# A change to a kernel

A Trainium2 kernel in raw Bass. Each change is traced through the code before it is run; then its result is given, and at the end why.

## The inputs

From the reference program:

~~~python
D_MODEL = 1024
BATCH = 1
SEQ = 512
DEPTH = 2
P_DIM = 256
D_FF = 2816
ML_HEADS = 4
ML_QK_DIM = 64
ML_V_DIM = 128
ML_CHUNK = 64
SW_Q_HEADS = 8
SW_KV_HEADS = 2
SW_HEAD_DIM = 64
WINDOW = 128
REL_BUCKETS = 32
REL_MAX_DIST = 128
EPS = 1e-6
ML_QK_W = ML_HEADS * ML_QK_DIM
ML_V_W = ML_HEADS * ML_V_DIM
SW_Q_W = SW_Q_HEADS * SW_HEAD_DIM
SW_KV_W = SW_KV_HEADS * SW_HEAD_DIM
SPLITS = (ML_QK_W, ML_QK_W, ML_V_W, ML_V_W, ML_HEADS, ML_HEADS, SW_Q_W, SW_KV_W, SW_KV_W, D_MODEL, D_MODEL)
D_IN = 2 * ML_QK_W + 2 * ML_V_W + 2 * ML_HEADS + SW_Q_W + 2 * SW_KV_W + 2 * D_MODEL
CHUNK = 128
D_MIX = D_MODEL
GMLP_HEADS = 4
GMLP_HEAD_DIM = 64
GMLP_W = GMLP_HEADS * GMLP_HEAD_DIM
SSD_HEADS = 6
SSD_HEAD_DIM = 64
SSD_W = SSD_HEADS * SSD_HEAD_DIM
SSD_GROUPS = 2
SSD_STATE = 64
SSD_CONV = 4
SSD_XBC = SSD_W + 2 * SSD_GROUPS * SSD_STATE
MLA_HEADS = 6
MLA_NOPE = 64
MLA_ROPE = 32
MLA_V = 64
MLA_W = MLA_HEADS * MLA_V
MLA_Q_RANK = 384
MLA_KV_RANK = 256
ROPE_BASE = 10000.0
def setup_inputs(seed=0):
    out = dict(first_inputs(seed))
    for name, value in second_inputs(seed + 1).items():
        if name != "x":
            out[name + "_2"] = value
    return out
def setup_inputs(seed=0):
    import zlib
    import numpy as np
    out = dict(_drawn_inputs(seed))
    spreads = {}
    factors = {'b_igate': 64.0,
     'q_norm': 6.9,
     'k_norm': 5.016,
     'sinks': 8.0,
     'ple_norm': 3.348,
     'norm_mix_g_2': 3.145,
     'gmlp_v_norm_g_2': 8.0,
     'gmlp_b_s_2': 8.0,
     'ssd_conv_b_2': 3.773,
     'ssd_norm_g_2': 18.49,
     'mla_q_norm_g_2': 8.0,
     'mla_kv_norm_g_2': 8.0,
     'norm_mlp_g_2': 2.956,
     'final_norm_g_2': 7.833,
     'ssd_d_2': 8.0}
    for name, (base, spread) in spreads.items():
        noise = np.random.default_rng([zlib.crc32(name.encode()), seed]).standard_normal(out[name].shape)
        drawn = base * np.exp(spread * noise) if base else spread * noise
        out[name] = __import__('jax').numpy.asarray(drawn.astype(out[name].dtype))
    for name, factor in factors.items():
        out[name] = (out[name] * factor).astype(out[name].dtype)
    return out
~~~

## The kernel

This version passes the check below. Parts that the changes do not touch are left out, as marked.

~~~python
from contextlib import ExitStack
import concourse.bass as bass
from concourse import mybir
F32 = mybir.dt.float32
F32R = mybir.dt.float32r
ALU = mybir.AluOpType
ACT = mybir.ActivationFunctionType
AX = mybir.AxisListType
P = 128
S = 512
D = 1024
KT = D // P
NT = S // P
# ... lines 14 to 31 left out
MLA_D = 96
# ... lines 33 to 51 left out
C_IDENT, C_ROT, C_DUP0, C_DUP1, C_MQS, C_MSQ, C_TRI, C_BACK = [P * n for n in range(8)]
C_SEL = C_ROT + MLA_D
CONSTS = 8 * P
TOEP = 384
TOEP_REP = P // SW_H
class Block1:
    base_slab, slabs, base_tile, tiles = 0, B1_SLABS, 0, B1_TILES
    norms, base_norm = 4, 0
class Block2:
    base_slab, slabs = 2 * B1_SLABS, B2_SLABS
    base_tile, tiles = 2 * B1_TILES, B2_TILES
    norms, base_norm = 2, 8
class Last:
    norms, base_norm = 0, 12
def at(layer, per_layer, const, i=None, step=0):
    e = const if layer is None else layer * per_layer + const
    return e if i is None else e + i * step
def program(nc, a):
    ctx = ExitStack()
    with ctx:
        cursor = [16512]
        def place(name, shape, dt=F32, offset=None):
            size = 4
            for n in shape[1:]:
                size *= n
            if offset is None:
                offset = cursor[0]
                cursor[0] += (size + 31) // 32 * 32
            return nc.alloc_sbuf_tensor_at(name, shape, dt, offset=offset)
        def sem(name):
            return ctx.enter_context(nc.semaphore(name))
        par2 = place("par2", [P, R2])
        p2 = place("p2", [P, 2 * R2 + KT])
        first_gains = place("first_gains", [P, 5 * KT])
        small = place("small", [P, 64])
        g_first = small[:, 48:48 + KT]
        d_skip_now = place("d_skip_now", [P, 3])
# ... lines 89 to 95 stand in the diff
        cursor[0] = 9 * 2048
        x_sb = place("x_sb", [P, KT, S])
        xh = place("xh", [P, KT, S], F32R)
        xl = place("xl", [P, KT, S], F32R)
        raw = [place(f"raw{n}", [P, SLAB]) for n in range(RAW_SLOTS)]
        wh = [place(f"wh{n}", [P, SLAB], F32R) for n in range(SPLIT_SLOTS)]
        wl = [place(f"wl{n}", [P, SLAB], F32R) for n in range(SPLIT_SLOTS)]
        tmp_all = place("tmp_all", [P, 4, S])
        tmp = [tmp_all[:, n, :] for n in range(4)]
        rstd = place("rstd", [P, S])
        acc = place("acc", [P, S])
        var = place("var", [P, S])
        const = place("const", [P, CONSTS])
        ones = place("ones", [P, P])
        union = cursor[0]
        gate_h = place("gate_h", [P, KT, 8], F32R)
        gate_l = place("gate_l", [P, KT, 8], F32R)
        gate_raw = place("gate_raw", [P, KT, 8])
        sel4 = place("sel4", [ML_H, P])
        a_col = place("a_col", [P, NT, SSD_H], offset=union + 1024)
        dt_col = place("dt_col", [P, NT, SSD_H], offset=union + 1024 + 96)
        c_col = place("c_col", [P, NT, ML_H])
        assert cursor[0] <= 63 * 2048 and union + 1280 <= cursor[0]
        cursor[0] = 63 * 2048
        bias_at = cursor[0]
        bias = place("bias", [P, SW_H, 2 * P])
        rope = place("rope", [MLA_D, 2, S], offset=bias_at)
        region = cursor[0]
        assert region % 2048 == 0
        def at_kb(name, kb, shape, dt=F32):
            return place(name, shape, dt, offset=region + int(kb * 1024))
        hh = at_kb("hh", 0, [P, FT, S], F32R)
# ... lines 128 to 135 left out
        toep = place("toep", [P, TOEP], offset=bias_at)
# ... lines 137 to 141 left out
        sv_tok = at_kb("sv_tok", 36, [P, NT, P])
        kk = at_kb("kk", 38, [P, SW_KV, S])
        num_sb = at_kb("num_sb", 50, [P, ML_H, S])
        hbl = at_kb("hbl", 50, [P, 4, S], F32R)
        ml_w = at_kb("ml_w", 58, [P, 1280])
        ml_p = at_kb("ml_p", 63, [P, 1280])
        neg_m = at_kb("neg_m", 76, [P, S])
        neg_md = at_kb("neg_md", 78, [P, S])
        gate = [at_kb(f"gate{n}", kb, [P, S])
                for n, kb in enumerate((80, 82, 84, 86, 44, 46, 48, 42, 58, 60, 62, 64, 66))] + tmp[0:3]
        ml_rows = [at_kb(f"ml_row{n}", 68 + 2 * n, [ML_H, S]) for n in range(4)]
        ml_rows += [at_kb(f"ml_row{4 + n}", 58 + 2 * n, [ML_H, S]) for n in range(5)]
        qk_sq = at_kb("qk_sq", 58, [P, 5, S])
        lg = at_kb("lg", 68, [P, 2, SW_G, 2 * P])
        pt_sb = at_kb("pt_sb", 76, [P, 2, SW_G, P])
        mh = at_kb("mh", 24, [P, KT, S], F32R)
        ml = at_kb("ml", 0, [P, KT, S], F32R)
        gate_sg = at_kb("gate_sg", 0, [P, KT, S])
        p_tok = at_kb("p_tok", 16, [P, NT, 2 * P])
        pth = at_kb("pth", 20, [P, 2, S], F32R)
        ptl = at_kb("ptl", 24, [P, 2, S], F32R)
        proj2 = at_kb("proj2", 0, [P, 18, S])
        q96 = at_kb("q96", 0, [MLA_D, MLA_H, S])
        k96 = at_kb("k96", 12, [MLA_D, MLA_H, S])
        conv = at_kb("conv", 36, [P, 5, S])
        xs_tok = at_kb("xs_tok", 46, [P, NT, 384])
        v_tok = at_kb("v_tok", 46, [P, NT, 384])
        cqh = at_kb("cqh", 52, [P, 3, S], F32R)
        cql = at_kb("cql", 58, [P, 3, S], F32R)
        ckh = at_kb("ckh", 64, [P, 2, S], F32R)
        ckl = at_kb("ckl", 68, [P, 2, S], F32R)
        gv_sq = at_kb("gv_sq", 72, [P, 2, S])
# ... lines 174 to 179 stand in the diff
        y_sq = at_kb("y_sq", 77, [P, 3, S])
        c_sq = at_kb("c_sq", 14, [P, 5, S])
        k_rot = at_kb("k_rot", 26, [P, S])
        rot_sin = at_kb("rot_sin", 28, [P, S])
        v_ft = at_kb("v_ft", 30, [P, 2, S])
        prob = at_kb("prob", 60, [P, 4, S])
        prob_t = [at_kb(f"prob_t{n}", kb, [P, NT, S]) for n, kb in ((0, 72), (1, 52))]
        y_sb = at_kb("y_sb", 16, [P, KT, S])
        out_tok = at_kb("out_tok", 32, [P, NT, D])
        assert region + 88 * 1024 <= nc.sbuf_usable_end, (region + 88 * 1024, nc.sbuf_usable_end)
        ident = const[:, C_IDENT:C_IDENT + P]
        dup = [const[:, c:c + P] for c in (C_DUP0, C_DUP1)]
        mask_qs = const[:, C_MQS:C_MQS + P]
        mask_sq = const[:, C_MSQ:C_MSQ + P]
        rot96 = const[0:MLA_D, C_ROT:C_ROT + MLA_D]
        tri_st = const[:, C_TRI:C_TRI + P]
        bank = [ctx.enter_context(nc.psum_tensor(f"bank{n}", [P, S], F32)) for n in range(4)]
        mb = ctx.enter_context(nc.psum_tensor("mb", [P, 4, S], F32))
        B4, B5, B6, B7 = (mb[:, n, :] for n in range(4))
        scratch = nc.dram_tensor("toeplitz_rows", [SW_H, P, TOEP], F32, kind="Internal").ap()
        names = """split_done slab_used hi_ready tile_ready tile_evacuated setup_first setup_const setup_rows setup_rel
            setup_read setup_t setup_copied rel_psum toep_row toep_out toep_in consts_ready
            x_final sq_ready ss_ready ss_psum inv_var rstd_ready xl_ready
            silu_done hidden_ready gate_landed gate_split gates_psum gate_pre log1p ml_rows_done emt_done
            v_turned v_copied c_turned c_copied bc_ready bc_copied w_ready sc_ready p_ready pv_done abs_done
            head_done num_sq ml_ss ml_inv ml_rs ml_bc ml_bc_read mo_done ha_rounded ha_ready
            qk_squared qk_ss qk_inv qk_rs qk_bc qk_bc_read qk_normed kk_psum kk_copied
            lg_ready lg_read mx_ready ex_ready pn_ready pt_ready pt_copied o_ready o_done
            sig_done mixed_ready p_landed p_turned pt_split sg_done kr_landed
            gelu_done gv_squared gv_ss gv_inv gv_rs gv_normed gv_turned gv_copied ws_landed ws_turned ws_copied
            gm_psum gm_done conv_done conv_silu z_silu xs_turned xs_copied
            dt_pre dt_log dt_rows_done dcol_turned dcol_copied cb_ready cb_copied abc_ready abc_copied sw_ready
# ... lines 212 to 219 left out
        def tiles_out(B, L, t, i=None, step=0):
            return at(L, B.tiles, B.base_tile + t + 1 + TILE_BANKS, i, step)
        def tiles_in(B, L, t, i=None, step=0):
# ... lines 223 to 229 left out
        def _(sp):
            def load(B, L, n, view, src, i=None, step=0):
                need = sp.lower_val(at(L, B.slabs, B.base_slab + n + 1, i, step))
                sp.dma_start(view(raw[n % RAW_SLOTS]), src).wait_op(s.split_done, need, "sem-ge")\
# ... lines 234 to 236 left out
            def cols(w, L, c0, width, i=None, step=0):
                c = c0 if i is None else i * step + c0
                sl = slice(c0, c0 + width) if i is None else bass.ds(c, width)
                return w[bass.ds(L, 1), :, sl].rearrange("l (k p) c -> p (l k) c", p=P)
            def rows2c(w, L, r0, c0, i=None, step=0):
                sl = slice(r0, r0 + 2 * P) if i is None else bass.ds(i * step + r0, 2 * P)
                return w[bass.ds(L, 1), sl, c0:c0 + S].rearrange("l (k p) c -> p (l k) c", p=P)
            sp.dma_start(ident, a["const_pack"][:, C_IDENT:C_IDENT + P]).then_inc(s.setup_first, 16)
            for t in range(NT):
                sp.dma_start(x_tok[:, t, :], a["x"][0, t * P:(t + 1) * P, :]).then_inc(x_landed[t], 16)
            def ffn(L, wi, wo, n):
                with sp.Fori(0, FT // 2) as i:
# ... lines 249 to 252 left out
                for half in range(2):
                    n0 = n + 2 * FT + half * (FT // 2)
                    with sp.Fori(0, 2) as i:
# ... lines 256 to 259 left out
            with sp.Fori(0, 2) as L:
                ffn(L, a["ffn1_wi"], a["ffn1_wo"], S_FFN1)
                sp.wait_ge(s.toep_out, 16)
                need = sp.lower_val(tiles_out(Block1, L, T_FFN1 + 43))
                sp.dma_start(bias[:], bass.AP(scratch.tensor, P - 1, [[TOEP - 1, P], [P * TOEP, SW_H], [1, 2 * P]]))\
                  .wait_op(s.tile_evacuated, need, "sem-ge").then_inc(s.toep_in, 16)
                with nc.allow_non_contiguous_dma("eight columns and parameters of a few bytes"):
                    need = sp.lower_val(L + 1)
                    sp.dma_start(gate_raw[:], cols(a["w_in"], L, GATE_COL, 8)).wait_op(s.gate_split, need, "sem-ge")\
                      .then_inc(s.gate_landed, 16)
                    for c, name in ((0, "b_igate"), (1, "b_fgate")):
                        sp.dma_start(b_gate_now[:, c:c + 1], a[name][bass.ds(L, 1), :].rearrange("l h -> h l"))\
                          .then_inc(s.small_landed, 16)
                sp.dma_start(sinks_now[:], a["sinks"][bass.ds(L, 1), :].to_broadcast([P, SW_H])).then_inc(s.small_landed, 16)
                with sp.Fori(0, 3) as i:
                    for u in range(4):
                        load(Block1, L, S_IN + u, as3(KT, P), cols(a["w_in"], L, u * P, P, i, 4 * P), i, 4)
                for u in range(6):
                    load(Block1, L, S_IN + 12 + u, as3(KT, P), cols(a["w_in"], L, SQ_COL + u * P, P))
                with sp.Fori(0, 4) as i:
                    for u in range(4):
                        load(Block1, L, S_GATE + u, as3(KT, P), cols(a["w_in"], L, GA_COL + u * P, P, i, 4 * P), i, 4)
                for n, w in ((S_A, "w_a"), (S_B, "w_b")):
                    for u in range(4):
                        load(Block1, L, n + u, as3(4, 2 * P), cols(a[w], L, u * 2 * P, 2 * P))
                with sp.Fori(0, 2) as i:
                    for j in range(4):
                        load(Block1, L, S_OUT + j, as3(KT, P), cols(a["w_out"], L, j * P, P, i, 4 * P), i, 4)
                ffn(L, a["ffn2_wi"], a["ffn2_wo"], S_FFN2)
                for j in range(KT):
                    if j == 5:
                        need = sp.lower_val(tiles_out(Block1, L, T_FFN2 + 51))
                        sp.dma_start(p_tok[:], a["p"][bass.ds(L, 1), 0].rearrange("l (t p) c -> p (l t) c", p=P))\
                          .wait_op(s.tile_evacuated, need, "sem-ge").then_inc(s.p_landed, 16)
                    load(Block1, L, S_PLE + j, as3(KT, P), cols(a["w_ple_gate"], L, j * P, P))
                for d in range(2):
                    load(Block1, L, S_PLE + 8 + d, as3(2, S), cols(a["w_ple"], L, d * S, S))
            sp.wait_ge(s.lg_read, 16)
            sp.dma_start(rope[:], a["rope_pack"]).then_inc(s.rope_landed, 16)
            with sp.Fori(0, 2) as L:
                B = Block2
                w_in = a["w_in_2"]
                view = lambda c0, c1: (lambda r: r[:, 0:KT * MLA_D].rearrange("p (k c) -> p k c", k=KT)[:, :, c0:c1])
                for u, tile in enumerate(ORDER2):
                    if u == 4:
# ... lines 305 to 311 stand in the diff
                                sp.dma_start(dt_now[:, c:c + 1], a[name][bass.ds(L, 1), :].rearrange("l h -> h l"))\
                                  .then_inc(s.small_landed, 16)
                            for half in range(2):
                                skip = a["ssd_d_2"][bass.ds(L, 1), :].rearrange("l (i two) -> l two i", two=2)[:, half, :]
                                sp.dma_start(d_skip_now[half * 64:half * 64 + 64], skip.to_broadcast([64, 3]))\
                                  .then_inc(s.small_landed, 16)
                    if u == U_DT:
                        with nc.allow_non_contiguous_dma("six columns"):
                            load(B, L, S2_IN + u, view(0, SSD_H), cols(w_in, L, DT_COL, SSD_H))
                            sp.dma_start(view(64, MLA_D)(raw[(S2_IN + u) % RAW_SLOTS]), cols(w_in, L, KR_COL, 32))\
                              .then_inc(s.kr_landed, 16)
                    else:
                        c0 = tile * P if tile < 12 else CQ_COL + (tile - 13) * P
                        load(B, L, S2_IN + u, as3(KT, P), cols(w_in, L, c0, P))
                for u in range(3):
                    load(B, L, S2_QB + u, as3(3, 2 * MLA_D), cols(a["mla_w_qb_2"], L, u * 2 * MLA_D, 2 * MLA_D))
                for u in range(3):
                    load(B, L, S2_KVB + u, as3(2, 2 * P), cols(a["mla_w_kvb_2"], L, u * 2 * P, 2 * P))
                with sp.Fori(0, 2) as i:
                    for j in range(4):
                        load(B, L, S2_OUT + j, as3(KT, P), cols(a["w_out_2"], L, j * P, P, i, 4 * P), i, 4)
                for half in range(2):
                    n0 = S2_MLP + half * 2 * HALF2
                    with sp.Fori(0, HALF2 // 4) as i:
                        for f in range(4):
                            load(B, L, n0 + f, as3(KT, P),
                                 cols(a["mlp_w1_2"], L, (half * HALF2 + f) * P, P, i, 4 * P), i, 4)
                    for dh in range(2):
                        with sp.Fori(0, 2) as i:
                            for q in range(4):
                                load(B, L, n0 + HALF2 + 8 * dh + q, as3(2, S),
                                     rows2c(a["mlp_w2_2"], L, half * HALF2 * P + q * 2 * P, dh * S, i, 8 * P), i, 4)
            for t in range(NT):
                sp.wait_ge(s.fin_copied, 2 * t + 2)
                sp.dma_start(a["out"][0, t * P:(t + 1) * P, :], out_tok[:, t, :]).then_inc(s.stored, 16)
            sp.wait_ge(s.stored, 16 * NT)
        @block.gpsimd
        def _(gp):
# ... lines 350 to 358 left out
            gp.tensor_copy(rel_wide[:], rel[:, :, None].to_broadcast([33, SW_H, TOEP_REP])).then_inc(s.consts_ready, 1)
# ... lines 360 to 366 left out
        def _(pe):
# ... lines 368 to 424 left out
            def turn(out, in_, k=P):
                if k == P:
                    return pe.transpose(out, in_, ident)
                return pe.matmul(out, in_, const[0:k, C_IDENT:C_IDENT + k], start=True, stop=True)
# ... lines 429 to 479 left out
            def mlstm(L):
# ... lines 481 to 489 left out
                for t in range(NT):
                    if t >= 2:
                        pe.wait_ge(s.v_copied, at(L, 5, t - 1))
                    for j in range(4):
                        last = turn(mb[:, 2 + t % 2, j * P:(j + 1) * P], proj[:, 4 + j, t * P:(t + 1) * P])
# ... lines 495 to 503 left out
                def minus_m(h):
                    if h:
                        pe.wait_ge(s.p_ready, at(L, 16, 4 * h))
                    if h < ML_H:
                        lhs, rhs = const[0:ML_H, C_IDENT + h:C_IDENT + h + 1].to_broadcast([ML_H, P]), acc[0:ML_H, :]
# ... lines 509 to 514 left out
                for h in range(ML_H):
                    tile, half = h // 2, 64 * (h % 2)
                    def scores(j):
# ... lines 518 to 525 left out
                        pe.matmul(mb[:, 1 - j % 2, 0:S - j * P], proj[half:half + 64, 2 + tile, j * P:(j + 1) * P],
# ... lines 527 to 568 left out
            def branch(L, n, t, h, l, ds=(0, 1)):
                for d in ds:
                    unit(Block1, L, n, t + d, h, l, kts=4, c0=d * P, pitch=2 * P, new=d == 0)
            def swa(L):
                pe.wait_ge(s.qk_squared, at(L, 1, 1))
                for u in range(5):
# ... lines 575 to 577 left out
                    last = pe.matmul(out, const[:, C_SEL:C_SEL + 32], qk_sq[:, u, :], start=True, stop=True)
# ... lines 579 to 583 left out
                for h in range(ML_H):
                    pe.matmul(mb[:, h, :], const[:, C_IDENT + 32 * h:C_IDENT + 32 * h + 1].to_broadcast([P, P]), acc[:],
                              start=True, stop=True).then_inc(s.ml_bc, 1)
                pe.wait_ge(s.qk_rs, at(L, 1, 1))
                for u in range(5):
# ... lines 589 to 594 left out
                    pe.matmul(mb[:, u % 4, :], const[r:r + 32, C_BACK:C_BACK + P], src, start=True, stop=True)\
# ... lines 596 to 598 left out
                for g in range(SW_KV):
                    last = pe.matmul(mb[:, 2 + g, :], dup[g], proj[:, 16, :], start=True, stop=True)
# ... lines 601 to 606 left out
                def logits(b):
# ... lines 608 to 611 left out
                    for i in range(SW_G):
                        h = g * SW_G + i
                        half = 64 * (h % 2)
                        out = mb[:, i % 2, (i // 2) * 2 * P + lo:(i // 2) * 2 * P + 2 * P]
# ... lines 616 to 619 left out
                for b in range(8):
# ... lines 621 to 635 left out
                    for side in sides:
                        for i in range(SW_G):
                            last = turn(mb[:, 2 + side, i * P:(i + 1) * P], lg[:, b % 2, i, side * P:(side + 1) * P])
# ... lines 639 to 658 left out
            def ple(L):
# ... lines 660 to 664 left out
                for k in range(2):
                    for t in range(NT):
                        last = turn(mb[:, k, t * P:(t + 1) * P], p_tok[:, t, k * P:(k + 1) * P])
# ... lines 668 to 684 left out
                ffn(L, 2, S_FFN2, T_FFN2, FT)
                ple(L)
            def more_in2(L, u):
                wide = MLA_D if u == U_DT else P
                unit(Block2, L, S2_IN + u, T2_IN + u, xh, xl, width=wide, pitch=wide)
            def query_unit(L, h):
                unit(Block2, L, S2_QB + h // 2, T2_QB + h, cqh, cql, kts=3, width=MLA_D, c0=(h % 2) * MLA_D,
                     pitch=2 * MLA_D, new=h % 2 == 0)
            def gmlp(L):
                for u in range(4, 6):
                    more_in2(L, u)
                pe.wait_ge(s.gv_squared, at(L, 1, 1))
                pe.wait_ge(s.inv_var, norm_no(Block2, L, 0))
                for k in range(2):
                    last = pe.matmul(B4, ones[:], gv_sq[:, k, :], start=k == 0, stop=k == 1)
                last.then_inc(s.gv_ss, 1)
                pe.wait_ge(s.ws_landed, at(L, 16, 16))
                for h in range(4):
                    last = turn(B7[:, h * P:(h + 1) * P], ws_raw[:, h, :])
                last.then_inc(s.ws_turned, 1)
                for u in range(6, 8):
                    more_in2(L, u)
                pe.wait_ge(s.gv_normed, at(L, 1, 1))
                for t in range(NT):
                    for k in range(2):
                        o = (t % 2) * 2 * P + k * P
                        last = turn(mb[:, 1 + t // 2, o:o + P], proj2[:, 2 + k, t * P:(t + 1) * P])
                last.then_inc(s.gv_turned, 1)
                for u in range(8, 10):
                    more_in2(L, u)
                pe.wait_ge(s.gv_copied, at(L, 1, 1))
# ... lines 716 to 728 stand in the diff
                pe.wait_ge(s.conv_silu, at(L, 1, 1))
                pe.wait_ge(s.gm_done, at(L, 1, 1))
                for t in range(NT):
                    for k in range(3):
                        last = turn(mb[:, t, k * P:(k + 1) * P], conv[:, k, t * P:(t + 1) * P])
                last.then_inc(s.xs_turned, 1)
                more_in2(L, U_Z + 1)
                pe.wait_ge(s.dt_rows_done, at(L, 1, 1))
                pe.wait_ge(s.xs_copied, at(L, 1, 1))
                for t in range(NT):
                    turn(B5[:, t * SSD_H:(t + 1) * SSD_H], acc[0:SSD_H, t * P:(t + 1) * P], SSD_H)
                    last = turn(B5[:, 64 + t * SSD_H:64 + (t + 1) * SSD_H], var[0:SSD_H, t * P:(t + 1) * P], SSD_H)
                last.then_inc(s.dcol_turned, 1)
                def products(g):
                    for j in range(NT):
                        c = 4 * g + j
                        if c >= 2:
                            pe.wait_ge(s.cb_copied, at(L, 8, c - 1))
                        elif c == 0:
                            pe.wait_ge(s.dcol_copied, at(L, 1, 1))
                        if c == 5:
                            pe.wait_ge(s.y_done, at(L, 3, 1))
                        pe.matmul(mb[:, 1 + j % 2, 0:S - j * P], conv[64 * g:64 * g + 64, 3, j * P:(j + 1) * P],
                                  conv[64 * g:64 * g + 64, 4, j * P:S], start=True, stop=True).then_inc(s.cb_ready, 1)
                def decays(h):
                    if h:
                        pe.wait_ge(s.abc_copied, at(L, SSD_H, h))
                    pe.matmul(B4, const[0:SSD_H, C_IDENT + h:C_IDENT + h + 1].to_broadcast([SSD_H, P]), acc[0:SSD_H, :],
                              start=True, stop=True).then_inc(s.abc_ready, 1)
                decays(0)
                more_in2(L, U_Z + 2)
                more_in2(L, U_C)
                for h in range(SSD_H):
# ... lines 762 to 766 left out
                    if h < 4:
                        more_in2(L, U_C + 1 + h)
# ... lines 769 to 780 left out
                    if h == SSD_H - 1:
                        pe.wait_ge(s.c_rs, at(L, 1, 1))
                        pe.wait_ge(s.abc_copied, at(L, SSD_H, SSD_H))
                        for g in range(2):
                            last = pe.matmul(mb[:, g, :], const[:, C_IDENT + 64 * g:C_IDENT + 64 * g + 1].to_broadcast([P, P]),
                                             tmp[2][:], start=True, stop=True)
                        last.then_inc(s.c_bc, 1)
                    out = mb[half:half + 64, 2 + tile % 2, :]
# ... lines 789 to 796 left out
            def mla(L):
# ... lines 798 to 814 left out
                for g in range(2):
                    last = pe.matmul(mb[:, 2 + g, :], const[:, C_IDENT + 64 * g:C_IDENT + 64 * g + 1].to_broadcast([P, P]),
                                     tmp[0][:], start=True, stop=True)
                last.then_inc(s.y_bc, 1)
                for h in range(MLA_H):
# ... lines 820 to 825 left out
                    pe.matmul(mb[0:MLA_D, 2 + (h + 1) % 2, :], rot96, q96[:, h, :], start=True, stop=True)\
# ... lines 827 to 830 left out
                    for t in range(NT):
                        last = pe.matmul(mb[:, h % 2, t * 64:(t + 1) * 64], v_ft[64:P, h % 2, t * P:(t + 1) * P],
                                         const[64:P, C_IDENT + 64:C_IDENT + P], start=True, stop=True)
# ... lines 834 to 845 left out
                def turned(c):
# ... lines 847 to 850 left out
                    for j in range(n + 1):
                        last = turn(mb[:, c % 2, j * P:(j + 1) * P], prob[:, c % 4, j * P:(j + 1) * P])
                    last.then_inc(s.at_ready, 1)
                def head_out(h):
# ... lines 855 to 858 left out
                    for j in range(NT):
                        last = pe.matmul(mb[half:half + 64, 2 + h % 2, j * P:S], v_tok[:, j, h * 64:h * 64 + 64],
# ... lines 861 to 911 left out
            for c in range(2 * NT):
# ... lines 913 to 915 left out
                for j in range(4):
                    last = turn(mb[:, c % 4, j * P:(j + 1) * P], y_sb[:, 4 * side + j, t * P:(t + 1) * P])
                last.then_inc(s.fin_turned, 1)
        @block.scalar
        def _(act):
# ... lines 921 to 1065 left out
            act.dma_start(const[:, P:CONSTS], a["const_pack"][:, P:CONSTS]).then_inc(s.setup_const, 16)
# ... lines 1067 to 1083 left out
            act.dma_start(scratch.rearrange("h (r e) c -> (h r) e c", e=SW_H), toep[:, None, :].to_broadcast([P, SW_H, TOEP]))\
# ... lines 1085 to 1149 left out
            def mla(L):
# ... lines 1151 to 1154 left out
                act.activation(k96[64:MLA_D, :, :], k_rot[64:MLA_D, None, :].to_broadcast([32, MLA_H, S]), ACT.Copy)\
# ... lines 1156 to 1161 left out
                for h in range(MLA_H):
                    act.wait_ge(s.vt_psum, at(L, MLA_H, h + 1))
                    act.activation(v_tok[:, :, h * 64:h * 64 + 64], mb[:, h % 2, 0:NT * 64].rearrange("p (t c) -> p t c", t=NT),
# ... lines 1165 to 1167 left out
                def copied(c):
# ... lines 1169 to 1172 left out
                    act.activation(prob_t[h % 2][:, 0:n + 1, n * P:(n + 1) * P],
                                   mb[:, c % 2, 0:(n + 1) * P].rearrange("p (j q) -> p j q", j=n + 1), ACT.Copy)\
# ... lines 1175 to 1205 left out
        def _(dve):
# ... lines 1207 to 1291 left out
            def mlstm(L):
# ... lines 1293 to 1299 left out
                for t in range(NT):
                    dve.wait_ge(s.v_turned, at(L, 5, t + 1))
                    dve.tensor_copy(mv_tok[:, t, :], mb[:, 2 + t % 2, :]).then_inc(s.v_copied, 1)
# ... lines 1303 to 1307 left out
                dve.tensor_tensor_scan(fc[:], ones[0:ML_H, 0:1].to_broadcast([ML_H, S]), lf[:], 0.0, ALU.mult, ALU.add)
# ... lines 1309 to 1320 left out
                def minus_m(h):
                    dve.wait_ge(s.bc_ready, at(L, ML_H + 1, h + 1))
                    dve.tensor_copy(neg_m[:], B4)
                    dve.tensor_tensor(neg_md[:].rearrange("p (t q) -> p t q", t=NT), B4.rearrange("p (t q) -> p t q", t=NT),
                                      mask_sq[:, None, :].to_broadcast([P, NT, P]), ALU.add).then_inc(s.bc_copied, 1)
# ... lines 1326 to 1329 left out
                for h in range(ML_H):
                    for j in range(NT):
# ... lines 1332 to 1337 left out
                        dve.scalar_tensor_tensor(out=ml_p[:, o:o + w], in0=mb[:, 1 - j % 2, 0:w], scalar=0.125,
# ... lines 1339 to 1365 left out
            def swa(L):
# ... lines 1367 to 1375 left out
                for h in range(ML_H):
                    dve.wait_ge(s.ml_bc, at(L, ML_H, h + 1))
                    dve.tensor_tensor(num_sb[:, h, :], num_sb[:, h, :], mb[:, h, :], ALU.mult).then_inc(s.ml_bc_read, 1)
                for u in range(5):
                    gain = small[:, 0:1] if u < 4 else par1[:, R_KN:R_KN + 1]
                    dve.wait_ge(s.qk_bc, at(L, 5, u + 1))
                    dve.scalar_tensor_tensor(out=proj[:, 12 + u, :], in0=proj[:, 12 + u, :], scalar=gain,
                                             in1=mb[:, u % 4, :], op0=ALU.mult, op1=ALU.mult).then_inc(s.qk_bc_read, 1)
# ... lines 1384 to 1386 left out
                for g in range(SW_KV):
                    last = dve.tensor_copy(kk[:, g, :], mb[:, 2 + g, :])
# ... lines 1389 to 1393 left out
                def biased(b):
# ... lines 1395 to 1398 left out
                    for side in range(2):
                        last = dve.tensor_tensor(of_side(lg[:, b % 2], side)[:, :, lo:2 * P],
                                                 mb[:, side, :].rearrange("p (i k) -> p i k", i=2)[:, :, lo:2 * P],
# ... lines 1402 to 1415 left out
                for b in range(8):
# ... lines 1417 to 1430 left out
                    for side in ((0, 1) if n else (1,)):
                        last = dve.tensor_copy(pt_sb[:, side].rearrange("p i q -> p (i q)"), mb[:, 2 + side, :])
# ... lines 1433 to 1457 left out
            def ple(L):
# ... lines 1459 to 1462 left out
                for k in range(2):
                    last = split(pth[:, k, :], ptl[:, k, :], mb[:, k, :])
                last.then_inc(s.pt_split, 1)
                for j in range(6, KT):
                    scaled_tile(Block1, L, 3, T_PLE + j, gate_sg[:, j, :])
                for j in range(KT):
                    dve.wait_ge(s.sg_done, at(L, KT, j + 1))
                    read_tile(Block1, L, T_PLE + KT + j, gate_sg[:, j, :], gate_sg[:, j, :], inc=3 if j == KT - 1 else 1)
                    dve.drain()
                    dve.tensor_tensor(x_sb[:, j, :], x_sb[:, j, :], gate_sg[:, j, :], ALU.add)
                    if j == 3:
                        dve.tensor_copy(g_first, first_gains[:, bass.ds(L * KT + KT, KT)])
                        first_half(Block1, L, Block1.norms, g_first)
            with dve.Fori(0, 2) as L:
                dve.tensor_copy(par1[:], p1[:, bass.ds(L * R1, R1)])
                dve.drain()
                ffn(L, 0, g_first, par1[:, R_MIX:R_MIX + KT], T_FFN1, 0)
                norm(Block1, L, 1, par1[:, R_MIX:R_MIX + KT])
                dve.wait_ge(s.small_landed, at(L, 3 * 16, 3 * 16))
                dve.wait_ge(s.gate_landed, at(L, 16, 16))
                split(gate_h[:], gate_l[:], gate_raw[:]).then_inc(s.gate_split, 1)
                for u in range(12):
                    more_in(L, u)
                mlstm(L)
                dve.wait_ge(s.toep_in, at(L, 16, 16))
                swa(L)
                gated(L)
                ffn(L, 2, par1[:, R_FFN2:R_FFN2 + KT], par1[:, R_PLE:R_PLE + KT], T_FFN2, FT)
                ple(L)
            def more_in2(L, u):
                tile = ORDER2[u]
# ... lines 1494 to 1500 stand in the diff
                                  ALU.add)
                for tap in range(3):
                    lag = 3 - tap
                    dve.drain()
                    last = dve.scalar_tensor_tensor(out=conv[:, k, lag:S], in0=proj2[:, 7 + k, 0:S - lag], scalar=w(tap),
# ... lines 1506 to 1532 stand in the diff
                dve.wait_ge(s.small_landed, at(L, 5 * 16, 2 * 3 * 16 + 5 * 16))
                dve.tensor_scalar(tmp[2][0:SSD_H, :], proj2[0:SSD_H, 12, :], dt_now[:, 0:1], None, ALU.add)\
                   .then_inc(s.dt_pre, 1)
                dve.wait_ge(s.gm_psum, at(L, 1, 1))
                for k in range(2):
                    last = dve.tensor_tensor(proj2[:, k, :], mb[:, k, :], proj2[:, k, :], ALU.mult)
                last.then_inc(s.gm_done, 1)
            def ssd(L):
                pre, e1 = tmp[2][0:SSD_H, :], tmp[3][0:SSD_H, :]
                more_in2(L, U_Z)
                dve.wait_ge(s.xs_turned, at(L, 1, 1))
                for t in range(NT):
                    last = dve.tensor_copy(xs_tok[:, t, :], mb[:, t, 0:384])
                last.then_inc(s.xs_copied, 1)
                dve.wait_ge(s.dt_log, at(L, 1, 1))
                dve.scalar_tensor_tensor(out=var[0:SSD_H, :], in0=pre, scalar=0.0, in1=e1, op0=ALU.max, op1=ALU.add)
                dve.tensor_scalar(small[0:SSD_H, 2:3], small[0:SSD_H, 1:2], -1.0, None, ALU.mult)
                dve.drain()
                dve.tensor_scalar(tmp[0][0:SSD_H, :], var[0:SSD_H, :], small[0:SSD_H, 2:3], None, ALU.mult)
                dve.drain()
                dve.tensor_tensor_scan(acc[0:SSD_H, :], ones[0:SSD_H, 0:1].to_broadcast([SSD_H, S]), tmp[0][0:SSD_H, :], 0.0,
                                       ALU.mult, ALU.add).then_inc(s.dt_rows_done, 1)
                more_in2(L, U_Z + 1)
                dve.wait_ge(s.dcol_turned, at(L, 1, 1))
                dve.tensor_scalar(a_col[:].rearrange("p t h -> p (t h)"), B5[:, 0:NT * SSD_H], -1.0, None, ALU.mult)
                dve.tensor_copy(dt_col[:].rearrange("p t h -> p (t h)"), B5[:, 64:64 + NT * SSD_H]).then_inc(s.dcol_copied, 1)
                dve.drain()
                def products(g):
                    for j in range(NT):
                        o, w = ML_OFF[j], S - j * P
                        dve.wait_ge(s.cb_ready, at(L, 8, 4 * g + j + 1))
                        dve.tensor_copy(cb[:, o:o + w], mb[:, 1 + j % 2, 0:w]).then_inc(s.cb_copied, 1)
                def decays(h):
                    dve.wait_ge(s.abc_ready, at(L, SSD_H, h + 1))
                    dve.tensor_copy(tmp[0][:], B4)
                    dve.tensor_tensor(tmp[1][:].rearrange("p (t q) -> p t q", t=NT), B4.rearrange("p (t q) -> p t q", t=NT),
                                      mask_sq[:, None, :].to_broadcast([P, NT, P]), ALU.add).then_inc(s.abc_copied, 1)
                def latent(k):
                    more_in2(L, U_C + k)
# ... lines 1572 to 1579 left out
                more_in2(L, U_Z + 2)
                latent(0)
                for h in range(SSD_H):
# ... lines 1583 to 1608 left out
                    if h % 2:
# ... lines 1610 to 1612 left out
                        dve.scalar_tensor_tensor(out=conv[:, tile, :], in0=conv[:, tile, :], scalar=d_skip_now[:, tile:tile + 1],
                                                 in1=mb[:, 2 + tile % 2, :], op0=ALU.mult, op1=ALU.add)
# ... lines 1615 to 1617 left out
            def mla(L):
# ... lines 1619 to 1670 left out
                def head_split(h):
                    half = 64 * (h % 2)
                    dve.wait_ge(s.ao_ready, at(L, MLA_H, h + 1))
                    split(xh[half:half + 64, 5 + h // 2, :], xl[half:half + 64, 5 + h // 2, :],
                          mb[half:half + 64, 2 + h % 2, :]).then_inc(s.ao_done, 1)
# ... lines 1676 to 1685 left out
            def rotate(L, h):
                dve.wait_ge(s.rot_psum, at(L, 1 + MLA_H, h + 2))
                dve.tensor_tensor(rot_sin[0:MLA_D, :], mb[0:MLA_D, 2 + (h + 1) % 2, :], rope[:, 1, :], ALU.mult)\
# ... lines 1689 to 1693 left out
            with dve.Fori(0, 2) as L:
                B = Block2
                dve.tensor_copy(par2[:], p2[:, bass.ds(L * R2, R2)])
# ... lines 1697 to 1705 left out
                for half in range(2):
                    t0 = T2_MLP + half * (HALF2 + 8)
                    with dve.Fori(0, HALF2 // 4) as i:
                        for f in range(4):
                            ta, tb = tmp[f % 2], tmp[2 + f % 2]
                            scaled_tile(B, L, 1, t0 + f, ta[:], i, 4)
                            dve.drain()
                            dve.scalar_tensor_tensor(out=tb[:], in0=ta[:], scalar=0.0, in1=ta[:], op0=ALU.max, op1=ALU.mult)
                            dve.drain()
                            j = i * 4 + f
                            split(hh[:, j, :], hl[:, j, :], tb[:]).then_inc(s.hidden_ready, 1)
                    for j in range(KT):
                        add_x(B, L, t0 + HALF2 + j, j, inc=3 if half and j == KT - 1 else 1)
                        if half and j == 3:
                            dve.tensor_copy(g_first, first_gains[:, bass.ds(L * KT + 3 * KT, KT)])
                            first_half(B, L, B.norms, g_first)
            norm(Last, None, 0, None)
            dve.wait_ge(s.rstd_ready, 13)
            for j in range(KT):
                last = dve.scalar_tensor_tensor(out=y_sb[:, j, :], in0=x_sb[:, j, :], scalar=p2[:, 2 * R2 + j:2 * R2 + j + 1],
                                                in1=rstd[:], op0=ALU.mult, op1=ALU.mult)
            last.then_inc(s.fin_y, 1)
            for c in range(2 * NT):
                t, side = c // 2, c % 2
                dve.wait_ge(s.fin_turned, c + 1)
                dve.tensor_copy(out_tok[:, t, side * S:(side + 1) * S], mb[:, c % 4, :]).then_inc(s.fin_copied, 1)
ML_OFF = [0, 512, 896, 1152]
X_ORDER = (0, 1, 4, 2, 5, 3, 6, 7)
N_ROWS = 10 + 1 + 4 + 2
def constants(np):
    pack = np.zeros((P, CONSTS), np.float32)
# ... lines 1737 to 1744 stand in the diff
    pack[:, C_MQS:C_MQS + P] = np.where(r[None, :] <= r[:, None], 0.0, NEG)
    pack[:, C_MSQ:C_MSQ + P] = np.where(r[None, :] >= r[:, None], 0.0, NEG)
    for i in range(16):
        pack[80 + i, C_ROT + 64 + i] = -1.0
        pack[64 + i, C_ROT + 80 + i] = 1.0
    pack[:, C_TRI:C_TRI + P] = r[None, :] >= r[:, None]
    dist = 255 - np.arange(TOEP)
    far = 16 + (np.log(np.maximum(dist, 1) / 16) / np.log(128 / 16) * 16).astype(np.int32)
    bucket = np.where(dist < 16, dist, np.minimum(far, 31))
    inside = (dist >= 0) & (dist < P)
    onehot = ((np.arange(32)[:, None] == bucket[None, :]) & inside[None, :]).astype(np.float32)
    onehot = np.concatenate([onehot, np.where(inside, 0.0, NEG).astype(np.float32)[None, :]])
    rope = np.zeros((MLA_D, 2, S), np.float32)
    rope[:, 0] = 1.0
    inv_freq = np.power(np.float32(10000.0), -np.arange(16, dtype=np.float32) / np.float32(16))
    ang = np.arange(S, dtype=np.float32)[:, None] * inv_freq[None, :]
    for part in (64, 80):
        rope[part:part + 16, 0] = np.cos(ang).T
        rope[part:part + 16, 1] = np.sin(ang).T
    return {"const_pack": pack, "sel4": sel4, "onehot": onehot, "rope_pack": rope}
_INS = ['x', 'p', 'ffn1_norm', 'ffn1_wi', 'ffn1_wo', 'mix_norm', 'w_in', 'b_igate', 'b_fgate', 'ml_out_norm', 'q_norm',
        'k_norm', 'sinks', 'rel_bias', 'w_a', 'w_b', 'w_out', 'ffn2_norm', 'ffn2_wi', 'ffn2_wo', 'ple_norm', 'w_ple_gate',
        'w_ple', 'norm_mix_g_2', 'w_in_2', 'gmlp_v_norm_g_2', 'gmlp_w_s_2', 'gmlp_b_s_2', 'ssd_conv_w_2', 'ssd_conv_b_2',
        'ssd_dt_bias_2', 'ssd_a_log_2', 'ssd_d_2', 'ssd_norm_g_2', 'mla_q_norm_g_2', 'mla_w_qb_2', 'mla_kv_norm_g_2',
        'mla_w_kvb_2', 'w_out_2', 'norm_mlp_g_2', 'mlp_w1_2', 'mlp_w2_2', 'final_norm_g_2']
def kernel(**inputs):
    import numpy as _np
    import concourse.bacc as _bacc
    from concourse import mybir as _mybir
    from concourse.bass_utils import run_bass_kernel_spmd as _run
    nc = _bacc.Bacc("TRN2", target_bir_lowering=False, num_devices=1)
# ... lines 1776 to 1784 left out
~~~

## The check

Each version is built for the chip and then run in the instruction-level simulator with its race detector on. The run must end, and the outputs must be finite and agree with the reference within bounds. A version can fail by a data race, a semaphore race, a deadlock, NaN or inf, wrong values, a read of memory that it has not written, or a refusal by the build. The simulator fills memory that was never written with NaN and refuses most reads of bytes that still belong to an earlier tile.

## Change 1, to the kernel above

~~~diff
--- before.py
+++ after.py
@@ -89,7 +89,6 @@
         dt_now = place("dt_now", [SSD_H, 2])
         b_gate_now = place("b_gate_now", [ML_H, 2])
         sinks_now = place("sinks_now", [P, SW_H])
-        bs_now = place("bs_now", [4, P], offset=cursor[0])
         p1 = place("p1", [P, 2 * R1])
         par1 = place("par1", [P, R1])
         assert cursor[0] <= 9 * 2048, cursor[0]
@@ -174,6 +173,7 @@
         gv_tok = at_kb("gv_tok", 76, [P, NT, 2 * P])
         ws_t = at_kb("ws_t", 80, [P, 4, P])
         ws_raw = at_kb("ws_raw", 82, [P, 4, P])
+        bs_now = at_kb("bs_now", 84, [2, 2, P])
         cb = at_kb("cb", 72, [P, 1280])
         sd_w = at_kb("sd_w", 77, [P, 1280])
         sd_p = at_kb("sd_p", 82, [P, 1280])
@@ -305,7 +305,7 @@
                         need = sp.lower_val(at(L, B.tiles, B.base_tile + TILE_BANKS))
                         sp.dma_start(ws_raw[:], a["gmlp_w_s_2"][bass.ds(L, 1)].rearrange("l h t s -> t (l h) s"))\
                           .wait_op(s.tile_evacuated, need, "sem-ge").then_inc(s.ws_landed, 16)
-                        sp.dma_start(bs_now[:], a["gmlp_b_s_2"][bass.ds(L, 1)].rearrange("l h t -> (l h) t"))\
+                        sp.dma_start(bs_now[:], a["gmlp_b_s_2"][bass.ds(L, 1)].rearrange("l (k h) t -> h (l k) t", h=2))\
                           .then_inc(s.small_landed, 16)
                         with nc.allow_non_contiguous_dma("parameters of a few bytes"):
                             for c, name in ((0, "ssd_dt_bias_2"), (1, "ssd_a_log_2")):
@@ -716,13 +716,14 @@
                 pe.wait_ge(s.ws_copied, at(L, 1, 1))
                 pe.wait_ge(s.small_landed, at(L, 5 * 16, 2 * 3 * 16 + 5 * 16))
                 for k in range(2):
+                    pe.matmul(mb[:, k, :], const[0:2, C_BACK:C_BACK + P], bs_now[:, k, None, :].to_broadcast([2, NT, P]),
+                              start=True, stop=False)
                     for c in range(NT):
                         for par in range(2):
                             h = 2 * k + par
                             out = mb[64 * par:64 * par + 64, k, c * P:(c + 1) * P]
-                            pe.matmul(out, gv_tok[:, c, h * 64:h * 64 + 64], ws_t[:, h, :], start=True, stop=False)
-                            last = pe.matmul(out, const[0:4, C_IDENT + h:C_IDENT + h + 1].to_broadcast([4, 64]),
-                                             bs_now[:], start=False, stop=True)
+                            last = pe.matmul(out, gv_tok[:, c, h * 64:h * 64 + 64], ws_t[:, h, :], start=False,
+                                             stop=c == NT - 1)
                 last.then_inc(s.gm_psum, 1)
             def ssd(L):
                 more_in2(L, U_Z)
@@ -1494,7 +1495,6 @@
                 rows = (0, MLA_D) if u == U_DT else (0, P)
                 scaled_tile(Block2, L, 0, T2_IN + u, proj2[rows[0]:rows[1], tile, :], rows=rows)
             def convolve(L, k):
-                more_in2(L, 4 + k)
                 w = lambda tap: par2[:, Q_CW + 5 * tap + k:Q_CW + 5 * tap + k + 1]
                 dve.drain()
                 dve.tensor_scalar(conv[:, k, :], proj2[:, 7 + k, :], w(3), par2[:, Q_CB + k:Q_CB + k + 1], ALU.mult,
@@ -1506,27 +1506,31 @@
                                                     in1=conv[:, k, lag:S], op0=ALU.mult, op1=ALU.add)
                 return last
             def gmlp(L):
-                for u in range(4):
+                for u in range(5):
                     more_in2(L, u)
-                for k in range(2):
-                    convolve(L, k)
+                convolve(L, 0)
+                more_in2(L, 5)
                 dve.wait_ge(s.gv_ss, at(L, 1, 1))
                 invert(tmp[0][:], B4, 1.0 / (2 * P)).then_inc(s.gv_inv, 1)
                 dve.wait_ge(s.ws_turned, at(L, 1, 1))
                 dve.tensor_tensor(ws_t[:], B7.rearrange("p (h t) -> p h t", h=4),
                                   tri_st[:, None, :].to_broadcast([P, 4, P]), ALU.mult).then_inc(s.ws_copied, 1)
-                convolve(L, 2)
+                more_in2(L, 6)
                 dve.wait_ge(s.gv_rs, at(L, 1, 1))
                 for k in range(2):
                     last = dve.scalar_tensor_tensor(out=proj2[:, 2 + k, :], in0=proj2[:, 2 + k, :],
                                                     scalar=par2[:, Q_GV + k:Q_GV + k + 1], in1=tmp[1][:], op0=ALU.mult,
                                                     op1=ALU.mult)
                 last.then_inc(s.gv_normed, 1)
-                convolve(L, 3)
+                convolve(L, 1)
+                more_in2(L, 7)
                 dve.wait_ge(s.gv_turned, at(L, 1, 1))
                 for q in range(2):
                     last = dve.tensor_copy(gv_tok[:, 2 * q:2 * q + 2, :].rearrange("p t c -> p (t c)"), mb[:, 1 + q, :])
                 last.then_inc(s.gv_copied, 1)
+                convolve(L, 2)
+                convolve(L, 3)
+                more_in2(L, 8)
                 convolve(L, 4).then_inc(s.conv_done, 1)
                 more_in2(L, U_DT)
                 dve.drain()
@@ -1737,8 +1741,8 @@
     r = np.arange(P)
     pack[:, C_IDENT:C_IDENT + P] = np.eye(P)
     for half in range(2):
-        pack[64 * half:64 * half + 64, C_SEL + 16 * half:C_SEL + 16 * half + 16] = 1.0
-        pack[16 * half::32, C_BACK + 64 * half:C_BACK + 64 * half + 64] = 1.0
+        pack[64 * half:64 * half + 64, C_SEL + half:C_SEL + 32:2] = 1.0
+        pack[half::32, C_BACK + 64 * half:C_BACK + 64 * half + 64] = 1.0
     sel4 = (np.arange(ML_H)[:, None] == r[None, :] // 32).astype(np.float32)
     pack[:, C_DUP0:C_DUP0 + P] = r[:, None] == r[None, :] % 64
     pack[:, C_DUP1:C_DUP1 + P] = r[:, None] == 64 + r[None, :] % 64
~~~

### Trace

1. Hunks in order.
- `bs_now` leaves the parameter area, where its explicit offset laid it over `p1`.
- It becomes `at_kb("bs_now", 84, [2, 2, P])`.
- Its DMA source is rearranged to `h (l k) t`.
- PE `gmlp`: one bias matmul per bank `mb[:, k, :]` opens the group, and the sixteen head matmuls use `start=False`.
- `convolve` loses its `more_in2(L, 4 + k)`, and DVE `gmlp` calls tiles and convolutions separately.
- `constants`: the columns of C_SEL and the rows of C_BACK change from blocks of 16 to alternate columns and rows 0 and 1.

2. Space and neighbours of the new `bs_now`. Its size is 2·128·4 = 1024 bytes, so it covers 84 to 85 KiB of the region, inside the asserted 88. `ws_raw` ends at 82 + 2 = 84 and `ws_t` ends at 82. `gv_tok` is 76 to 80, and `gv_sq` is 72 to 76. Overlaps are `sd_p` (82 to 87) and `gate[2]` (84 to 86). Hidden-layer storage declared in an omitted line may reach there too. The old placement passed an explicit offset, so `cursor` never moved for it and `p1` stays where it was.

3. Can the DMA overwrite live bytes? SP issues `ws_raw` with `.wait_op(s.tile_evacuated, need, "sem-ge")`, where need is `B.base_tile + TILE_BANKS` plus L·tiles. That equals `tiles_out` for t = -1, so all tiles of block 1 (L=0), or of the previous layer of block 2 (L=1), are evacuated. The Trainium skill's DMA page says a wait is taken on the issuing sequencer before dispatch, so the following `bs_now` DMA is also issued after it. The last hidden operands of ffn2 were read by matmuls whose tiles are among those counted. `gate[2]` is block 1 mixing data, and `sd_p` of L=0 is consumed before that layer's output tiles. Each is older than the count, provided the omitted placements hold nothing longer-lived there.

4. Can a later writer destroy the bias before PE reads it? `sd_p` belongs to `ssd`. DVE reaches `ssd` after `dve.wait_ge(s.gm_psum, at(L, 1, 1))`, which the last gating matmul increments. Other producers of the SSD weights depend on `abc_copied` or `cb_copied`, both DVE increments inside `ssd`. Matmuls complete in program order, so the bias read has finished. No printed buffer written between the DMA and that read covers 84 to 85.

5. DMA shape and count. The source for one layer is [1, 4, 128]; with h=2 the head index is 2k+h, giving [2, 2, 128] with strides 128 and 256 and a contiguous last dim. The destination has the same shape. l has size 1 and stride 512 = 2·256, so `(l k)` merges. `small_landed` still gets 1 + 2 + 2 = 5 DMAs per layer, and the thresholds are 176 at L=0 and 256 at L=1. Both partitions are fully written, so no NaN is read.

6. Bias matmul values. `const[0:2, C_BACK:C_BACK + P]` is K=2, M=128. From `pack[half::32, ...]`, row 0 is one on columns 0 to 63 and zero after; row 1 is one on columns 64 to 127. The output at m<64 is `bs[0,k,t]` = head 2k, and at m≥64 it is head 2k+1, repeated for four chunks. That matches `h = 2 * k + par`. N = 4·128 = 512, one bank. Both operands start at partition 0 and are float32. The moving operand is three-dimensional while the output is two-dimensional; element counts agree. Whether the builder demands equal ranks is not printed, so this stays a small residue.

7. Written bits. For k=0 the bias matmul has `start=True` over all four quadrants and all 512 columns, so every bit of B4 is cleared and then set, with the bias stored. Trip c=0, par=0 writes partitions 0 to 63, columns 0 to 127, `start=False`: it adds. Par=1 adds on 64 to 127. Trip c=2 adds on columns 256 to 383, and c=3 on 384 to 511 with stop. There is no second start in the bank, so nothing is lost. k=1 does the same in B5. The skill says `last_mm` has no observable effect on hardware. Only TensorE's own ordered writes meet here.

8. Are B4 and B5 free? B4 held `gv_ss`, read by DVE's `invert`; B5 and B6 held the turned tiles, read by the `gv_tok` copies. PE waits `gv_copied`, later on DVE than both. The full-bank write at k=1 starts while DVE may be convolving from SBUF only, or evacuating tile banks other than `mb`.

9. DVE tile order. Old: 0-3, then 4, 5, 6, 7, 8 through `convolve`, then U_DT. New: `range(5)` gives 0-4, then 5, 6, 7, 8, U_DT. The same sequence, so bank and count arithmetic is unchanged. Does each convolution still have its tile? `convolve(k)` previously followed tile 4+k. Now conv 0 follows 4, conv 1 follows 5 and 6, conv 2 and 3 follow 7, and conv 4 follows 8. Each begins with `dve.drain()`, so the read-after-write on `proj2` is fenced, and each tap has its own drain. `conv_done` hangs on convolution 4, after all the others.

10. Circular waits. PE: tiles 4, 5, `gv_ss`, `ws_turned`, 6, 7, wait `gv_normed`, `gv_turned`, 8, 9, wait `gv_copied`. DVE: through 5, wait `gv_ss`, `ws_copied`, 6, wait `gv_rs`, `gv_normed`, 7, wait `gv_turned`, `gv_copied`, 8, 9. PE reaches 7 without anything past DVE tile 5, and the bank turns that 8 and 9 need are for earlier tiles if TILE_BANKS is four (`bank` has four). `gv_rs` depends on `gv_inv`, already given. Every position of a tile relative to a wait equals the old one; only arithmetic convolutions moved. No cycle.

11. Moved convolutions and temporaries. They touch `conv`, `proj2[:, 7+k]` and `par2` only. `tmp[0]`, `tmp[1]`, `ws_t` and `gv_tok` are disjoint. The normalisation's `proj2[:, 2 + k]` was written in tiles 0-3 and has convolution 0's drains behind it.

12. The constants in `swa`. `C_SEL + half : C_SEL + 32 : 2` puts the half 0 sum on even output rows and half 1 on odd rows. All 32 columns still have ones, so no zero sum is inverted. The return matmul uses `const[r:r + 32, C_BACK:...]`, whose row r feeds columns 0-63 and row r+1 columns 64-127, for r a multiple of 32; the other thirty rows are zero. Row r of the source is even (half 0) and row r+1 is odd (half 1). They agree. C_SEL occupies columns 96-127 of the C_ROT block, clear of the rotation entries, which end at column 95. Other users, if any, lie in omitted lines; the printed norm broadcasts use C_IDENT at 32h and 64g.

13. Weighing. The riskiest new access is the DMA into 84-85 KiB, closed at its start by the `tile_evacuated` wait on the preceding SP instruction and at its end by `dve.wait_ge(s.gm_psum, ...)`. The residues are the rank of the broadcast moving operand and unseen uses of C_SEL or C_BACK. No fault has been followed to a failure; the forecast is that the version passes.

Verdict before the run: it passes the check (chance of passing: 86 in 100).

### Result

The version passed the check. It also gave the right result on a Trainium2 chip.

## Why change 1 passed

A near version read memory that it had not written, or went out of bounds:

~~~text
RuntimeError: Attempt to read data for sbuf tensor x_sb_60 (id: 17) accessed memory that's potentially conflicting with
  - bs_now_57 (line 80, 
~~~

From that version to this one:

~~~diff
--- before.py
+++ after.py
@@ -90,5 +90,4 @@
         b_gate_now = place("b_gate_now", [ML_H, 2])
         sinks_now = place("sinks_now", [P, SW_H])
-        bs_now = place("bs_now", [2, 2, P], offset=cursor[0])
         p1 = place("p1", [P, 2 * R1])
         par1 = place("par1", [P, R1])
@@ -175,4 +174,5 @@
         ws_t = at_kb("ws_t", 80, [P, 4, P])
         ws_raw = at_kb("ws_raw", 82, [P, 4, P])
+        bs_now = at_kb("bs_now", 84, [2, 2, P])
         cb = at_kb("cb", 72, [P, 1280])
         sd_w = at_kb("sd_w", 77, [P, 1280])
~~~

The easiest place to break was the storage of `bs_now`. Its shape goes from `[4, P]`, 512 bytes per partition, to `[2, 2, P]`, 1024 bytes.

The old placement used `offset=cursor[0]`, which does not advance the cursor. So `assert cursor[0] <= 9 * 2048` never counts those bytes, and the next buffers, `p1` and `par1`, lie over them. The near version kept that offset with the doubled size. Its message names `bs_now_57` as conflicting with a read of `x_sb_60`. By the code, `x_sb` starts at 9 * 2048 = 18432, so the 1024 bytes ran past that boundary. The exact cursor value depends on sizes that are not printed.

`at_kb("bs_now", 84, [2, 2, P])` moves the bias to 84 to 85 KiB of the region. That is above `ws_raw`, which ends at 84, and below the asserted 88. The space is shared over time with `gate[2]` and `sd_p`. The preceding SP instruction carries `.wait_op(s.tile_evacuated, need, "sem-ge")`, and the sequencer takes that wait before it issues the bias DMA. DVE enters `ssd` only after its `gm_psum` wait, which follows the bias reads.

The accumulation holds by the PSUM page: the one `start=True` matmul covers the whole bank, and every later matmul there adds.

The trace in hindsight. The forecast was right. Steps 2 to 4 decided it, by placing the buffer at 84 to 85 KiB and bounding its lifetime. They did not say that 1024 bytes at the old offset would reach `x_sb`.

Step 1 is false in "the rows of C_BACK change from blocks of 16". The old `pack[16 * half::32, ...]` set single rows, 0 and 16 of each 32; the new code sets rows 0 and 1 of each 32. Step 12 uses the right new rows.

The pass settles the step 6 doubt about operand rank: the build accepted the three-dimensional moving operand with a two-dimensional output. It also shows that no unseen user of C_SEL or C_BACK gives wrong values. Steps 3 and 4 (other overlays), 9 and 11 (`ORDER2`) and 10 (`TILE_BANKS`) leaned on left-out lines.

To carry over. When a buffer placed at an explicit offset changes shape, recompute its bytes per partition against the next live buffer, since an assertion on the cursor does not count it; after moving it, check who uses the new bytes before its DMA and after its last read.
